# A change to a kernel

A Trainium2 kernel in raw Bass. Each change is traced through the code before it is run; then its result is given, and at the end why.

## The inputs

From the reference program:

~~~python
D_MODEL = 1024
BATCH = 1
SEQ = 512
DEPTH = 1
HEAD_DIM = 64
SCALE = HEAD_DIM ** -0.5
EPS = 1e-6
NEG = -1e30
DIL_PAIRS = ((128, 1), (512, 4), (2048, 16))
N_DIL_GROUPS = len(DIL_PAIRS)
HEADS_A = 8
WIDTH_A = N_DIL_GROUPS * HEADS_A * HEAD_DIM
OUT_A = HEADS_A * HEAD_DIM
ROT_DIM_A = HEAD_DIM // 4
THETA_PARTIAL = 500000.0
HEADS_B_Q = 8
HEADS_B_KV = 2
WIDTH_B_Q = HEADS_B_Q * HEAD_DIM
WIDTH_B_KV = HEADS_B_KV * HEAD_DIM
OUT_B = WIDTH_B_Q
Q_BLOCK = 128
GRID_W = 64
THETA_AXIAL = 10000.0
N_BRANCHES = 2
IN_COLS = 3 * WIDTH_A + WIDTH_B_Q + 2 * WIDTH_B_KV + N_BRANCHES * D_MODEL
N_EXPERTS = 32
TOP_K = 4
D_FF = 1024
SWIGLU_LIMIT = 7.0
SWIGLU_ALPHA = 1.702
EXPERT_BLOCK = 128
DEPTH_2 = 2
CHUNK = 64
NEG_INF = -1e30
N_BRANCH = 3
BR_WIDTH = 512
SGU_BLOCK = 128
SGU_GROUPS = 8
SGU_GROUP_DIM = BR_WIDTH // SGU_GROUPS
MLA_HEADS = 8
MLA_NOPE = 64
MLA_ROPE = 32
MLA_V = 64
MLA_QK = MLA_NOPE + MLA_ROPE
MLA_Q_RANK = 256
MLA_KV_RANK = 128
ROPE_BASE = 10000.0
def setup_inputs(seed=0):
    out = dict(first_inputs(seed))
    for name, value in second_inputs(seed + 1).items():
        if name != "x":
            out[name + "_2"] = value
    return out
def setup_inputs(seed=0):
    import zlib
    import numpy as np
    out = dict(_drawn_inputs(seed))
    spreads = {}
    factors = {'b_gate': 6.055,
     'kn_a': 4.745,
     'qn_b': 3.036,
     'b_gate_up': 3.193,
     'b_down': 3.562,
     'sgu_ln_b_2': 5.314,
     'mla_q_norm_g_2': 5.081,
     'mla_kv_norm_g_2': 3.425}
    for name, (base, spread) in spreads.items():
        noise = np.random.default_rng([zlib.crc32(name.encode()), seed]).standard_normal(out[name].shape)
        drawn = base * np.exp(spread * noise) if base else spread * noise
        out[name] = __import__('jax').numpy.asarray(drawn.astype(out[name].dtype))
    for name, factor in factors.items():
        out[name] = (out[name] * factor).astype(out[name].dtype)
    return out
~~~

## The kernel

This version passes the check below. Parts that the changes do not touch are left out, as marked.

~~~python
from contextlib import ExitStack
import numpy as np
import concourse.bass as bass
from concourse import mybir
P = 128
S = 512
TT = S // P
D = 1024
E = 64
EPS = 1e-6
NEG = -1e30
ATT_SCALE = E ** -0.5
DILATIONS = ((128, 1), (512, 4), (2048, 16))
GRID_W = 64
NE, TOPK = 32, 4
# ... lines 16 to 20 left out
I32 = mybir.dt.int32
U32 = mybir.dt.uint32
ALU = mybir.AluOpType
ACT = mybir.ActivationFunctionType
AX = mybir.AxisListType
# ... lines 26 to 31 left out
def tiled(a):
    return a.reshape(TT, P, -1).transpose(1, 0, 2).reshape(P, -1)
# ... lines 34 to 45 left out
def constant_parts():
# ... lines 47 to 53 left out
    parts = [
        ("ident", np.eye(P)), ("ropeA_c", tiled(ca)), ("ropeA_s", tiled(sa)),
        ("ropeB_c", tiled(np.concatenate([rc, cc], 1))), ("ropeB_s", tiled(np.concatenate([rs, cs], 1))),
        ("ropeM_c", tiled(cm)), ("ropeM_s", tiled(sm)),
# ... lines 58 to 63 stand in the diff
    ]
    return [(n, np.ascontiguousarray(a, dtype=np.float32)) for n, a in parts]
class At(dict):
    def of(self, name):
        return self.get(name, 0)
# ... lines 69 to 71 left out
    def inside(self, i, by):
        c = At(self)
        for k, v in by.items():
            c[k] = self.of(k) + i * v
        return c
def build(nc, A, out):
    ctx = ExitStack()
    with ctx:
        consts = constant_parts()
# ... lines 81 to 87 stand in the diff
        CO = {}
        for n, a in consts:
            CO[n] = off
            off += a.shape[1]
        NCONST = off - CON
        GAINS = off
        off += 512
# ... lines 95 to 102 stand in the diff
        SM = QST + 1536
        GROW = SM + 1024
        BIG = GROW + 1536
        LB = BIG + 6144
        POST = MASKA
        def v(o, n, p=P, p0=0):
            return AR[p0:p0 + p, o:o + n]
        def v2(o, a, b, p=P, p0=0):
            return AR[p0:p0 + p, o:o + a * b].rearrange("p (a b) -> p a b", a=a)
        def v3(o, a, b, c, p=P, p0=0):
            return AR[p0:p0 + p, o:o + a * b * c].rearrange("p (a b c) -> p a b c", a=a, b=b)
        def dyn(o, n, p=P, p0=0):
            return AR[p0:p0 + p, bass.ds(o, n)]
        ident = v(CO["ident"], P)
        x3 = v2(X, TT, D)
        hT = v2(HT, 8, S)
        Wh = [v2(W, 4, 512), v2(W + 2048, 4, 512)]
        names = ("x0_in x1_in x2_in x3_in post_in gains_in const_in mask_in grow_in norm_sq norm_ms norm_sd norm_h tr tr_free "
# ... lines 121 to 127 stand in the diff
                 "bias_rows0 bias_rows1 seen post_ms post_sd "
# ... lines 129 to 135 stand in the diff
            return count + BASE
        def apart(eng, count):
            if not isinstance(count, int):
                eng.sem_inc(SEM["seen"])
        V, AC, G, PE = nc.vector, nc.scalar, nc.gpsimd, nc.tensor
        ENG = {"pe": PE, "act": AC, "dve": V, "pool": G}
        def fence(who, eng, c):
            ENG[who].drain().then_inc(SEM[who + "_done"], 1)
            for other in ("pe", "act", "dve", "pool"):
                if other != who:
                    eng.wait_ge(SEM[other + "_done"], c.of("fence") + 1)
                    apart(eng, c.of("fence") + 1)
            c["fence"] = c.of("fence") + 1
        def sp_after(sp, c):
            for other in ("pe", "act", "dve", "pool"):
                sp.wait_ge(SEM[other + "_done"], c.of("fence"))
                apart(sp, c.of("fence"))
        class Stage:
            def __init__(self, counts, sp=None, pe=None, act=None, dve=None, pool=None, lead=None):
                self.counts = counts
                self.lead = lead
                self.of_sp, self.of_pe, self.of_act, self.of_dve, self.of_pool = sp, pe, act, dve, pool
            def done(self, c):
                c.step(self.counts)
            def sp(self, sp, c):
                c["fence"] = c.of("fence") + 1
                if self.of_sp:
                    self.of_sp(sp, c)
                self.done(c)
            def pe(self, pe, c):
                fence("pe", pe, c)
                if self.of_pe:
                    self.of_pe(pe, c)
                self.done(c)
            def act(self, act, c):
                fence("act", act, c)
                if self.of_act:
                    self.of_act(act, c)
                self.done(c)
            def dve(self, dve, c):
                fence("dve", dve, c)
                if self.of_dve:
                    self.of_dve(dve, c)
                self.done(c)
            def pool(self, pool, c):
                fence("pool", pool, c)
                if self.of_pool:
                    self.of_pool(pool, c)
                self.done(c)
# ... lines 185 to 194 left out
        def tr_out(eng, who, c, k, dst, cnt, m=P):
            eng.wait_ge(SEM["tr"], up(c.of("tr") + k + 1))
            apart(eng, c.of("tr") + k + 1)
            src = PS[0:m, 4 + k % 4, 0:cnt * P].rearrange("p (a t) -> p a t", a=cnt)
            if len(dst.shape) == 4:
                src = src.rearrange("p a (u r) -> p a r u", r=4)
            if who == "act":
                AC.activation(dst, src, ACT.Copy).then_inc(SEM["tr_free"], 1)
            else:
                V.tensor_copy(dst, src).then_inc(SEM["tr_free"], 1)
        def dense_sp(sp, c, k, src):
            T = c.of("T") + k
            for h in range(2):
                for dst, s_ in [src(h)]:
                    if h == 0:
                        sp.wait_ge(SEM["w0_free"], up(T))
                        apart(sp, T)
                    else:
                        sp.wait_ge(SEM["mm"], up(4 * T))
                        apart(sp, 4 * T)
                    sp.dma_start(dst, s_).then_inc(SEM["w0_in" if h == 0 else "w1_in"], 16)
        def dense_pe(pe, c, k, lhsT, kt, ncols, before=None, moving=None):
            T = c.of("T") + k
            for h in range(2):
                pe.wait_ge(SEM["w0_in" if h == 0 else "w1_in"], 16 * T + 16)
                apart(pe, 16 * T + 16)
                for tt in range(TT):
                    if h == 0:
                        pe.wait_ge(SEM["ev"], up(4 * T + tt - 3))
                        apart(pe, 4 * T + tt - 3)
                    elif before:
                        before(tt)
                    if kt == 1:
                        hc = ncols // 2
                        last = PE.matmul(PS[:, tt, h * hc:(h + 1) * hc], lhsT(0, tt), Wh[h][:, 0, 0:hc],
                                         start=True, stop=True)
                    else:
                        for q in range(kt // 2):
                            kk = h * (kt // 2) + q
                            if moving:
                                last = PE.matmul(PS[:, tt], Wh[h][:, q, tt * P:(tt + 1) * P], moving(kk),
                                                 start=(kk == 0), stop=(kk == kt - 1))
                            else:
                                last = PE.matmul(PS[:, tt, 0:ncols], lhsT(kk, tt), Wh[h][:, q, 0:ncols],
                                                 start=(kk == 0), stop=(kk == kt - 1))
                    if h == 1:
                        last.then_inc(SEM["mm"], 1)
                if h == 0:
                    last.then_inc(SEM["w0_free"], 1)
        def unit(c, k, tt):
            return 4 * (c.of("T") + k) + tt + 1
        def rows(ap2d, kt, h, c0, ncols):
            src = ap2d.rearrange("(k p) n -> p k n", p=P)[:, h * (kt // 2):(h + 1) * (kt // 2), bass.ds(c0, ncols)]
            return Wh[h][:, 0:kt // 2, 0:ncols], src
        def in_order(dst, tt):
            return dst.rearrange("p a (u r) -> p a r u", r=4)[:, :, tt]
        def norm_stage(gain, HB, want_h2=False, natural=False, first=False):
            ss = v(SM, 4)
            sd = v(SM + 4, 4)
# ... lines 254 to 262 stand in the diff
                        act.wait_ge(SEM[f"x{tt}_in"], 16)
                    AC.activation(hb[:, tt], x3[:, tt], ACT.Square, accum_out=ss[:, tt:tt + 1]).then_inc(SEM["norm_sq"], 1)
# ... lines 265 to 275 left out
            def dve_(dve, c):
                def mean(tt):
# ... lines 278 to 280 left out
                    V.tensor_scalar(m, m, 1.0 / D, EPS, ALU.mult, ALU.add).then_inc(SEM["norm_ms"], 1)
                dve.wait_ge(SEM["grow_in"], 16 * c.of("grow") + 16)
# ... lines 283 to 293 left out
            def pe_(pe, c):
                if first:
                    pe.wait_ge(SEM["const_in"], 16)
# ... lines 297 to 301 left out
            def lead(sp, c):
# ... lines 303 to 307 left out
        def rotate(dst, src, tc, ts, nh, nb, half, paired=False):
# ... lines 309 to 326 left out
        def qk_tile(k, cfg, prev):
            nh = cfg["nh"]
            def pe_(pe, c):
# ... lines 330 to 335 left out
            def act_(act, c):
# ... lines 337 to 350 left out
            def dve_(dve, c):
                for tt in range(TT):
# ... lines 353 to 367 left out
                    nb, half, tc, ts = cfg["rope"]
                    w = nb * 2 * half
                    rot = st[:, :, 0:w]
                    rotate(rot, rot, v(tc + w * tt, w), v(ts + w * tt, w), nh, nb, half,
                           cfg.get("paired")).then_inc(SEM["qk_ready"], 1)
            return {"pe": pe_, "act": act_, "dve": dve_}
        QKT, VA, QBT, KBT, VB, OA, OB = (BIG + o for o in (0, 12288, 18432, 20480, 20992, 21504, 23552))
        w_in = A["w_in"]
        RA = (1, 8, CO["ropeA_c"], CO["ropeA_s"])
        RB = (2, 16, CO["ropeB_c"], CO["ropeB_s"])
        def pair_ins(tt):
            return [ST[tt][:, a * P:(a + 1) * P] for a in range(4)]
        def dst_pairs(base):
            def dst(c, k, tt):
# ... lines 382 to 389 left out
        cfgKB = {"nh": 2, "ncols": 256, "rope": RB, "cnt": 1,
# ... lines 391 to 394 left out
        QKC = {"tr": 4, "T": 1, "qk_ms": 4, "qk_sd": 4, "qk_ready": 4, "tile": 1}
        def constants():
            def sp_(sp, c):
                for tt in range(TT):
                    sp.dma_start(x3[:, tt], A["x"][0, tt * P:(tt + 1) * P]).then_inc(SEM[f"x{tt}_in"], 16)
                norm_mix.lead(sp, c)
# ... lines 401 to 407 stand in the diff
            first, inner = qk_tile(0, cfgA, None), qk_tile(0, cfgA, cfgA)
            qb, kb = qk_tile(6, cfgQB, cfgA), qk_tile(7, cfgKB, cfgQB)
            def qk_program(who):
                def run(eng, c):
                    if who == "dve":
                        eng.wait_ge(SEM["const_in"], 16)
                        eng.wait_ge(SEM["gains_in"], 16)
                    first[who](eng, c)
                    for i in range(1, 6):
                        inner[who](eng, c.inside(i, QKC))
# ... lines 418 to 430 stand in the diff
            def sp_(sp, c):
                for i in range(1, 6):
# ... lines 433 to 456 stand in the diff
            room = WIDE if wide else S
            tiles_of = [a["W"](i) // P for i in range(TT)]
# ... lines 459 to 469 left out
            def pe_(pe, c):
# ... lines 471 to 509 left out
            def act_(act, c):
# ... lines 511 to 531 left out
            def dve_(dve, c):
# ... lines 533 to 591 left out
        def transpose_stage(items, residues=False):
# ... lines 593 to 605 left out
            def pe_(pe, c):
                for k, tt, q, src, dst in units():
                    tr_pe(pe, c, k, [src[:, tt, (4 * q + a) * P:(4 * q + a + 1) * P] for a in range(4)])
            def dve_(dve, c):
# ... lines 610 to 621 left out
        def merge_stage(B, nbr, yT, w_branch, w_gate, gate_bias, gb_at):
# ... lines 623 to 627 left out
            def lead(sp, c0):
                dense_sp(sp, c0, 0, lambda h: rows(w_branch(c0, 0), 4, h, 0, 512))
            def sp_(sp, c0):
                sp_after(sp, c0)
                sp.dma_start(v(gb_at, nbr * D), gate_bias(c0).partition_broadcast(P)).then_inc(SEM["gb_in"], 16)
                for n in range(0, 2):
                    c = c0.inside(n, KC)
                    for b in range(nbr):
                        if n + b:
                            dense_sp(sp, c, 2 * b, lambda h: rows(w_branch(c0, b), 4, h, n * 512, 512))
                        dense_sp(sp, c, 2 * b + 1, lambda h: rows(w_gate[0](c0), 8, h, n * 512 + w_gate[1] + b * D, 512))
            def pe_(pe, c0):
# ... lines 640 to 644 left out
            def act_(act, c0):
# ... lines 646 to 659 left out
            def dve_(dve, c0):
# ... lines 661 to 664 left out
                for n in range(0, 2):
                    c = c0.inside(n, KC)
                    for b in range(nbr):
# ... lines 668 to 673 left out
                        def apply(tt):
# ... lines 675 to 682 left out
                            V.tensor_tensor(m, m, g, ALU.add).then_inc(SEM["applied"], 1)
# ... lines 684 to 692 left out
        def out_products(mT, w_out):
            def lead(sp, c0):
                dense_sp(sp, c0, 0, lambda h: rows(w_out(c0), 8, h, 0, 512))
            def sp_(sp, c0):
                dense_sp(sp, c0, 1, lambda h: rows(w_out(c0), 8, h, 512, 512))
            def pe_(pe, c0):
# ... lines 699 to 701 left out
        def out_stage(mT, w_out):
            lead, sp_, pe_ = out_products(mT, w_out)
            def dve_(dve, c0):
                for n in range(0, 2):
                    c = c0.inside(n, {"T": 1})
                    for tt in range(TT):
                        dve.wait_ge(SEM["mm"], up(unit(c, 0, tt)))
                        apart(dve, unit(c, 0, tt))
                        xs = dyn(X + tt * D + n * 512, 512)
                        V.tensor_tensor(xs, xs, PS[:, tt], ALU.add).then_inc(SEM["ev"], 1)
            return Stage({"T": 2}, sp=sp_, pe=pe_, dve=dve_, lead=lead)
        R = SC
        GATES, GT, BT = R + 2560, R + 2624, R + 3200
        WR = R + 3712
# ... lines 716 to 721 stand in the diff
                last = PE.matmul(PS[:, bank + n], v(GT + tt * P, P, NE), v(BD + n * 512, 512, NE), start=True, stop=True)
            last.then_inc(SEM["fin_mm"], 1)
        def router_stage():
            lg, mx, ix, e4, idxf = (v2(R, TT, NE), v2(R + 128, TT, 8), v2(R + 160, TT, 8),
                                    v2(R + 192, TT, 4), v2(R + 208, TT, 4))
            oh = v2(R + 256, 16, NE)
            M = v2(R + 768, TT, NE)
            tmp = v2(R + 896, 16, NE)
            posd = v2(R + 1408, TT, NE)
# ... lines 731 to 749 stand in the diff
                                         v2(WR, 8, NE)[:, k], start=(k == 0), stop=(k == 7))
                last.then_inc(SEM["logit_mm"], 1)
                pe.wait_ge(SEM["sel_rdy"], up(1))
# ... lines 753 to 758 left out
                last.then_inc(SEM["pos_mm"], 1)
                pe.wait_ge(SEM["gmat_rdy"], up(1))
                for tt in range(TT):
                    last = PE.transpose(PS[0:NE, 3, tt * P:(tt + 1) * P], Gm[:, tt], ident)
                last.then_inc(SEM["logit_mm"], 1)
                pe.wait_ge(SEM["gt_rdy"], up(1))
# ... lines 765 to 777 stand in the diff
                V.drain()
                for tt in range(TT):
# ... lines 780 to 784 left out
                V.drain().then_inc(SEM["top_rdy"], 1)
# ... lines 786 to 789 left out
                V.drain()
                oh4 = v3(R + 256, TT, 4, NE)
# ... lines 792 to 802 stand in the diff
                V.tensor_reduce(Gm, v3(R + 896, TT, 4, NE).rearrange("p t k e -> p t e k"), AX.X, ALU.add)
                V.drain().then_inc(SEM["gmat_rdy"], 1)
                dve.wait_ge(SEM["pos_mm"], up(1))
# ... lines 806 to 808 left out
                for tt in range(TT):
                    V.tensor_tensor(tmp[:, 4 * tt:4 * tt + 4], oh[:, 4 * tt:4 * tt + 4],
                                    posd[:, tt].unsqueeze(1).to_broadcast([P, 4, NE]), ALU.mult)
                V.drain()
# ... lines 813 to 819 stand in the diff
                V.tensor_copy(cnt, PS[0:1, 2, 0:NE])
                V.drain()
                V.tensor_tensor(t1, cnt.unsqueeze(2).to_broadcast([1, NE, 4]),
                                v(CO["steps"], 4, 1).unsqueeze(1).to_broadcast([1, NE, 4]), ALU.is_gt)
# ... lines 824 to 833 stand in the diff
                V.tensor_tensor(cm2, cmp_, nb.unsqueeze(1).to_broadcast([1, J, NE]), ALU.mult)
                bef, stf, of = v(TAB + 256, J, 1), v(TAB + 320, J, 1), v(TAB + 384, J, 1)
# ... lines 836 to 860 left out
                V.drain()
                V.tensor_copy(v(BE, J, 1).bitcast(I32), bef)
# ... lines 863 to 886 stand in the diff
            HB = P // 2
            def nblocks(eng):
                return eng.value_load(v(NBLK, 1, 1).bitcast(I32), min_val=1, max_val=MAXBLK)
# ... lines 890 to 908 stand in the diff
                for _ in range(6):
                    PE.nop().then_inc(SEM["ch_free"], 1)
                def gather_T(n, free=0):
                    pe.wait_ge(SEM["gathered"], 16 * n)
                    apart(pe, 16 * n)
                    for q in range(8):
                        last = PE.transpose(PS[:, 4 + q // 4, (q % 4) * P:(q % 4 + 1) * P], xg[:, q * P:(q + 1) * P], ident)
                        if q == 0 and free:
                            last.then_inc(SEM["ch_free"], free)
# ... lines 918 to 920 left out
                pe.wait_ge(SEM["bias_added"], up(4))
                gather_T(1)
                with pe.Fori(0, nb) as j:
# ... lines 924 to 926 left out
                    def arrived(q):
                        pe.wait_ge(SEM[f"ch{q}"], 16 * j + 16)
# ... lines 929 to 982 left out
            def act_(act, c):
                act.wait_ge(SEM["table_rdy"], up(1))
                nb = nblocks(act)
                def copy_T(n):
                    act.wait_ge(SEM["xt"], up(n))
                    apart(act, n)
                    AC.activation(v(XT, D), PS[:, 4:6].rearrange("p a b -> p (a b)"), ACT.Copy).then_inc(SEM["xt_free"], 1)
                copy_T(1)
                with act.Fori(0, nb) as j:
# ... lines 992 to 996 left out
                    def rows_ready():
                        act.wait_ge(SEM["ch_free"], up(6 * j + 12))
# ... lines 999 to 1001 left out
                    with act.If(few > 0):
                        for h in range(2):
                            act.wait_ge(SEM["ch_free"], up(6 * j + 8 + 2 * h))
                            apart(act, 6 * j + 8 + 2 * h)
                            AC.activation(v(GU_ + 512 * h, 512), PS[:, 4 + h], ACT.Copy).then_inc(SEM["gu_out"], 1)
# ... lines 1007 to 1010 left out
                        AC.activation(v(Y_ + 512, 512, HB), PS[HB:P, 7], ACT.Copy).then_inc(SEM["y_rdy"], 1)
                    with act.Else():
                        act.sem_inc(SEM["gu_out"], 2)
# ... lines 1014 to 1017 left out
                        AC.activation(y, PS[:, 6:8].rearrange("p a b -> p (a b)"), ACT.Copy).then_inc(SEM["y_rdy"], 1)
            def dve_(dve, c):
                nb = nblocks(dve)
                for tt in range(TT):
# ... lines 1022 to 1031 stand in the diff
                    e = entry(dve, BE, j, NE - 1)
                    here = entry(dve, BCOL, j, LISTS - 1)
                    after = entry(dve, BCOL, j + 2, LISTS - 1)
                    V.tensor_copy(v(BCUR, 16), dyn(BT + e * 16, 16))
                    dve.wait_ge(SEM["gathered"], 16 * j + 32)
                    apart(dve, 16 * j + 32)
                    V.tensor_copy(tok, column(ALLT, after))
                    V.drain().then_inc(SEM["tok_rdy"], 1)
# ... lines 1040 to 1060 left out
                    V.tensor_copy(rsc, column(ALLR, here)).then_inc(SEM["rsc_rdy"], 1)
            def pool_(pool, c):
                G.memset(xg, 0.0)
                G.memset(y, 0.0)
                G.drain()
                pool.wait_ge(SEM["table_rdy"], up(1))
                pool.wait_ge(SEM["h2_out"], 16)
                nb = nblocks(pool)
                def gather(n):
                    pool.wait_ge(SEM["tok_rdy"], up(n))
                    apart(pool, n)
                    G.indirect_dma_start(out=xg, out_offset=None, in_=H2D,
                                         in_offset=bass.IndirectOffsetOnAxis(ap=tok.bitcast(U32), axis=0),
                                         bounds_check=S - 1, oob_is_err=False).then_inc(SEM["gathered"], 16)
# ... lines 1075 to 1078 left out
                def scatter(n):
                    pool.wait_ge(SEM["y_rdy"], up(n))
                    apart(pool, n)
                    pool.wait_ge(SEM["rsc_rdy"], up(n))
                    apart(pool, n)
                    G.indirect_dma_start(out=YD, out_offset=bass.IndirectOffsetOnAxis(ap=rsc.bitcast(U32), axis=0),
                                         in_=y, in_offset=None,
                                         bounds_check=S * TOPK - 1, oob_is_err=False).then_inc(SEM["scattered"], 16)
                def scatter_over(n):
                    pool.wait_ge(SEM["scattered"], 16 * n)
                    apart(pool, 16 * n)
                    pool.sem_inc(SEM["rows_out"])
# ... lines 1091 to 1093 left out
                scatter(1)
                with pool.Fori(1, nb) as j:
                    next_rows(j + 3)
                    scatter_over(j)
                    scatter(j + 1)
                scatter_over(nb)
                pool.wait_ge(SEM["gathered"], nb * 16 + 32)
                apart(pool, nb * 16 + 32)
# ... lines 1102 to 1108 stand in the diff
                                     SEM[f"comb{tt}"], 16)
            def dve_(dve, c):
                for tt in range(TT):
# ... lines 1112 to 1117 left out
        def output_stage():
            def sp_(sp, c):
                sp_after(sp, c)
                sp.dma_start(out.rearrange("b (u r) d -> u (b r) d", r=4), x3).then_inc(SEM["x_out"], 16)
                sp.wait_ge(SEM["x_out"], 16)
# ... lines 1123 to 1127 left out
        def dense_hT(k0, cols, across=()):
            def lead(sp, c):
                dense_sp(sp, c, k0, lambda h: rows(w2(c), 8, h, *cols[0]))
            def sp_(sp, c):
                for k, (c0, n) in enumerate(cols):
                    if k:
                        dense_sp(sp, c, k0 + k, lambda h: rows(w2(c), 8, h, c0, n))
            def pe_(pe, c):
# ... lines 1136 to 1139 left out
        def sgu_stage():
            U, Vv, Z, WS, SCR, ROW = (LB + o for o in (0, 2048, 4096, 6144, 7168, 9216))
            lead, sp0, pe0 = dense_hT(0, [(0, 512), (512, 512), (1024, 512)])
            st = v(SM, 16)
            def sp_(sp, c):
                sp_after(sp, c)
                l = c.of("layer")
                sp.dma_start(v(POST, D), A["post_g_2"][bass.ds(l, 1)].rearrange("o w -> (o w)").partition_broadcast(P)).then_inc(
                    SEM["post_in"], 16)
                if l == 0:
                    norm_pre.lead(sp, c.inside(1, {"layer": 1}))
                sp.dma_start(v2(WS, 8, P), A["sgu_w_T"][bass.ds(l, 1)].rearrange("o s g t -> s (o g) t")).then_inc(SEM["ws_in"], 16)
                sp.dma_start(v(ROW, 1024), A["sgu_ln"][bass.ds(l, 1)].rearrange("o w -> (o w)").partition_broadcast(P)).then_inc(SEM["ws_in"], 16)
                sp.dma_start(v(SM + 32, 8), A["sgu_b_T"][bass.ds(l, 1)].rearrange("o t g -> t (o g)")).then_inc(SEM["ws_in"], 16)
                sp0(sp, c)
            def pe_(pe, c):
# ... lines 1156 to 1162 left out
            def act_(act, c):
# ... lines 1164 to 1184 left out
            def dve_(dve, c):
# ... lines 1186 to 1226 left out
        QM, KV, DN, CQT, CKVT, LROW, MQT, MKT = (LB + o for o in (0, 3072, 8192, 9856, 10880, 11392, 11776, 15872))
        def latent_stages():
            lead, sp0, pe0 = dense_hT(0, [(1536, 416), (1952, 512)], across=(1,))
            st = v(SM, 8)
            dn = v2(DN, TT, 416)
            def sp_(sp, c):
                sp_after(sp, c)
                sp.dma_start(v(LROW, 384), A["mla_norms"][bass.ds(c.of("layer"), 1)].rearrange("o w -> (o w)").partition_broadcast(P)).then_inc(
                    SEM["bdown_in"], 16)
                sp0(sp, c)
            def act_(act, c):
# ... lines 1238 to 1258 left out
            def dve_(dve, c):
# ... lines 1260 to 1286 left out
            def pe_(pe, c):
# ... lines 1288 to 1304 left out
            def act2(act, c):
                for n in range(2):
                    for tt in range(TT):
# ... lines 1308 to 1310 left out
                        dst = v3(QM, TT, 8, 96)[:, tt, 4 * n:4 * n + 4]
# ... lines 1312 to 1327 left out
            def heads():
# ... lines 1329 to 1357 left out
        def chunk_stages():
            c0s = 1952 + 512
            lead, sp0, pe_ = dense_hT(0, [(c0s, 512), (c0s + 512, 512), (c0s + 1024, 512), (c0s + 1536, 512)],
                                across=(0, 1, 3))
            def sp_(sp, c):
                sp0(sp, c)
            def act_(act, c):
# ... lines 1365 to 1374 left out
            def dve_(dve, c):
# ... lines 1376 to 1378 left out
            heads = Stage({"T": 4}, sp=sp_, pe=pe_, act=act_, dve=dve_, lead=lead)
# ... lines 1380 to 1414 left out
        def out_post_stage(mT, w_out, YO):
            lead, products_sp, pe_ = out_products(mT, w_out)
# ... lines 1417 to 1419 left out
            def sp_(sp, c):
                products_sp(sp, c)
            def act_(act, c):
                for n in range(2):
                    for tt in range(TT):
                        act.wait_ge(SEM["mm"], up(unit(c, n, tt)))
                        apart(act, unit(c, n, tt))
                        AC.activation(yo[:, tt, n * 512:(n + 1) * 512], PS[:, tt], ACT.Copy)
                        AC.activation(v(YO + 4096 + 2048 * n + 512 * tt, 512), PS[:, tt], ACT.Square,
                                      accum_out=sq[:, 4 * n + tt:4 * n + tt + 1]).then_inc(SEM["ev"], 1)
# ... lines 1430 to 1433 left out
            def dve_(dve, c):
                dve.wait_ge(SEM["post_in"], 16 * c.of("layer") + 16)
                for tt in range(TT):
                    s_ = st[:, tt:tt + 1]
                    dve.wait_ge(SEM["ev"], up(unit(c, 1, tt)))
# ... lines 1439 to 1441 left out
                    V.tensor_scalar(s_, s_, 1.0 / D, EPS, ALU.mult, ALU.add).then_inc(SEM["post_ms"], 1)
# ... lines 1443 to 1447 left out
                    V.drain()
                    V.tensor_tensor(x3[:, tt], x3[:, tt], yo[:, tt], ALU.add)
# ... lines 1450 to 1456 stand in the diff
            (lambda c: w_in, 5376), lambda c: A["b_gate"], BIG + 16384)
        out_1 = out_stage(mT, lambda c: A["w_out"])
        norm_ffn = norm_stage(lambda c: A["norm_ffn_g"], BIG, want_h2=True)
# ... lines 1460 to 1481 left out
        def _(sp):
            c = At()
# ... lines 1484 to 1490 stand in the diff
            merge_1.sp(sp, c)
            route.lead(sp, c)
# ... lines 1493 to 1523 left out
        def _(pe):
            c = At()
# ... lines 1526 to 1532 stand in the diff
            turn_merged_1.pe(pe, c)
            out_1.pe(pe, c)
# ... lines 1535 to 1554 left out
        @block.scalar
        def _(act):
            c = At()
# ... lines 1558 to 1564 stand in the diff
            turn_merged_1.act(act, c)
            out_1.act(act, c)
            norm_ffn.act(act, c)
# ... lines 1568 to 1586 left out
        @block.vector
        def _(dve):
            c = At()
# ... lines 1590 to 1596 stand in the diff
            turn_merged_1.dve(dve, c)
            out_1.dve(dve, c)
            norm_ffn.dve(dve, c)
# ... lines 1600 to 1619 left out
        def _(pool):
            c = At()
            for n in names:
                if n not in FROM_ZERO:
                    pool.sem_inc(SEM[n], BASE)
# ... lines 1625 to 1631 stand in the diff
            turn_merged_1.pool(pool, c)
            out_1.pool(pool, c)
            norm_ffn.pool(pool, c)
# ... lines 1635 to 1653 left out
def lay_out(inputs):
# ... lines 1655 to 1670 left out
    m["rel_rows"] = f["ca_rel_bias_2"][:, :, np.minimum(r + P - cc, 128) + 128].reshape(16, P, 256)
    gate_up = f["w_gate_up"].reshape(NE, 8, P, 4, 512)[:, :, :, [0, 2, 1, 3]].transpose(0, 3, 2, 1, 4)
    down = f["w_down"].reshape(NE, 2, 4, P, D).transpose(0, 1, 3, 2, 4)
# ... lines 1674 to 1682 stand in the diff
    from concourse.bass_utils import run_bass_kernel_spmd
    nc = bacc.Bacc("TRN2", target_bir_lowering=False, num_devices=1)
    m = lay_out(inputs)
    A = {k: nc.dram_tensor(f"in_{k}", a.shape, mybir.dt.from_np(a.dtype), kind="ExternalInput").ap() for k, a in m.items()}
# ... lines 1687 to 1690 left out
~~~

## The check

Each version is built for the chip and then run in the instruction-level simulator with its race detector on. The run must end, and the outputs must be finite and agree with the reference within bounds. A version can fail by a data race, a semaphore race, a deadlock, NaN or inf, wrong values, a read of memory that it has not written, or a refusal by the build. The simulator fills memory that was never written with NaN and refuses most reads of bytes that still belong to an earlier tile.

## Change 1, to the kernel above

~~~diff
--- before.py
+++ after.py
@@ -58,6 +58,7 @@
         ("chunk_mask", np.concatenate([np.zeros((P, S - P)), chunk], 1)), ("zeros", np.zeros((P, S))),
         ("before", (r[:, None] < r[None, :]) * 1.0), ("ones", np.ones((P, P))),
         ("tril_T", (r[:, None] <= r[None, :]) * 1.0),
+        ("iota_p", np.tile(np.arange(P), (P, 1))), ("slot1", tiled(np.arange(S * TOPK)) + 1),
         ("iota_e", np.tile(np.arange(NE), (P, 1))),
         ("iota_j", np.tile(np.arange(MAXBLK + 2), (P, 1))),
         ("steps", np.tile(np.arange(TOPK) * P, (P, 1))),
@@ -81,7 +82,6 @@
         AR = ctx.enter_context(nc.sbuf_tensor("arena", [P, 53200], F32))
         PS = ctx.enter_context(nc.psum_tensor("banks", [P, 8, 512], F32))
         H2D = nc.dram_tensor("h2_rows", [S, D], F32, kind="Internal").ap()
-        LIST = nc.dram_tensor("expert_lists", [S * NE, 1], I32, kind="Internal").ap()
         YD = nc.dram_tensor("expert_rows", [S * TOPK, D], F32, kind="Internal").ap()
         X, HT, W, CON = 0, 4096, 8192, 12288
         off = CON
@@ -95,8 +95,6 @@
         MASKA = off
         MW = TT * WIDE
         off += MW // 2
-        RVAL = off
-        off += 16
         SC = off
         PTS = SC + 3072
         QST = PTS + 1536
@@ -121,7 +119,7 @@
                  "w0_in w1_in w0_free mm ev qk_ms qk_sd qk_ready "
                  "biased qk sm p_rdy normed pt_rdy pt_free pv o_done "
                  "gb_in sig_in sig_out applied "
-                 "h2_out logit_mm top_rdy top_exp sel_rdy pos_mm addr_rdy list_in listed lists_in gathered gmat_rdy table_rdy "
+                 "h2_out logit_mm top_rdy top_exp sel_rdy pos_mm addr_rdy listed gathered gmat_rdy table_rdy "
                  "slot_in ch0 ch1 ch2 ch3 ch4 ch5 ch_free xt xt_free gu_rdy gu_out act_g sig_g act_rdy rows_out "
                  "y_rdy rsc_rdy tok_rdy scattered bdown_in comb0 comb1 comb2 comb3 gt_rdy bias_added fin_mm x_out "
                  "ws_in ws_rdy sgu_mm sgu_in ln_sd lat_ms lat_sd lat_rdy "
@@ -129,7 +127,7 @@
                  "pe_done act_done dve_done pool_done").split()
         SEM = {n: ctx.enter_context(nc.semaphore(n)) for n in names}
         BASE = 16
-        FROM_ZERO = set("x0_in x1_in x2_in x3_in post_in gains_in const_in mask_in grow_in w0_in w1_in h2_out gb_in list_in listed lists_in gathered slot_in ch0 ch1 ch2 "
+        FROM_ZERO = set("x0_in x1_in x2_in x3_in post_in gains_in const_in mask_in grow_in w0_in w1_in h2_out gb_in gathered slot_in ch0 ch1 ch2 "
                         "ch3 ch4 ch5 scattered bdown_in comb0 comb1 comb2 comb3 x_out ws_in bias_rows0 "
                         "bias_rows1 seen pe_done act_done dve_done pool_done".split())
         def up(count):
@@ -254,9 +252,13 @@
             hb = v2(HB, TT, D)
             def sp_(sp, c):
                 if want_h2:
+                    sp_after(sp, c)
                     sp.wait_ge(SEM["norm_h"], up(c.of("norm_h") + 4))
                     apart(sp, c.of("norm_h") + 4)
                     sp.dma_start(H2D.rearrange("(t p) d -> p t d", p=P), hb).then_inc(SEM["h2_out"], 16)
+                    for q in range(1, 6):
+                        sp.dma_start(v(BIG + 4096 * q, 4096), A["w_experts"][0, q]).then_inc(SEM[f"ch{q}"], 16)
+                    sp.wait_ge(SEM["h2_out"], 16)
             def act_(act, c):
                 def square(tt):
                     if first:
@@ -401,7 +403,6 @@
                 sp.dma_start(v(CON, NCONST), A["consts"]).then_inc(SEM["const_in"], 16)
                 heads_1.lead(sp, c)
                 sp.dma_start(v(GAINS, 512), A["qk_gains"].partition_broadcast(P)).then_inc(SEM["gains_in"], 16)
-                sp.dma_start(v(RVAL, 16).bitcast(I32), A["assignment"]).then_inc(SEM["mask_in"], 16)
                 sp.dma_start(v(MASKA, MW // 2).bitcast(BF16), A["masks"]).then_inc(SEM["mask_in"], 16)
             return Stage({}, sp=sp_)
         def project_first():
@@ -418,13 +419,21 @@
                     qb[who](eng, c)
                     kb[who](eng, c)
                     if who == "pe":
-                        for tt in range(TT):
+                        def turn_keys(tt):
                             eng.wait_ge(SEM["qk_ready"], up(c.of("qk_ready") + 28 + tt + 1))
-                            apart(eng, c.of("qk_ready") + 28 + tt + 1)
                             tr_pe(eng, c, 28 + tt, cfgKB["ins"](tt))
+                        for i in range(3):
+                            dense_pe(eng, c, 8 + i, lambda kk, tt: hT[:, kk, tt * P:(tt + 1) * P], 8, 512,
+                                     None if i else turn_keys)
                     if who == "act":
-                        for tt in range(TT):
-                            tr_out(eng, "act", c, 28 + tt, cfgKB["dst"](c, 7, tt), 1)
+                        for i in range(3):
+                            for tt in range(TT):
+                                if i == 0:
+                                    tr_out(eng, "act", c, 28 + tt, cfgKB["dst"](c, 7, tt), 1)
+                                eng.wait_ge(SEM["mm"], up(unit(c, 8 + i, tt)))
+                                AC.activation(v(VA + tt * 1536 + i * 512, 512), PS[:, tt], ACT.Copy).then_inc(SEM["ev"], 1)
+                    if who == "dve":
+                        eng.wait_ge(SEM["mask_in"], 16)
                 return run
             def lead(sp, c):
                 dense_sp(sp, c, 0, lambda h: rows(w_in, 8, h, 0, 512))
@@ -433,24 +442,11 @@
                     dense_sp(sp, c.inside(i, QKC), 0, lambda h: rows(w_in, 8, h, i * 512, 512))
                 dense_sp(sp, c, 6, lambda h: rows(w_in, 8, h, 4608, 512))
                 dense_sp(sp, c, 7, lambda h: rows(w_in, 8, h, 5120, 256))
-            heads = Stage({k: 8 * n for k, n in QKC.items()}, sp=sp_, pe=qk_program("pe"), act=qk_program("act"),
-                  dve=qk_program("dve"), lead=lead)
-            def v_sp(sp, c):
-                for i in range(0, 3):
-                    dense_sp(sp, c.inside(i, {"T": 1}), 0, lambda h: rows(w_in, 8, h, i * 512 + 3072, 512))
-            def v_pe(pe, c):
-                for i in range(0, 3):
-                    dense_pe(pe, c.inside(i, {"T": 1}), 0, lambda kk, tt: hT[:, kk, tt * P:(tt + 1) * P], 8, 512)
-            def v_act(act, c):
-                for i in range(0, 3):
-                    ci = c.inside(i, {"T": 1})
-                    for tt in range(TT):
-                        act.wait_ge(SEM["mm"], up(unit(ci, 0, tt)))
-                        apart(act, unit(ci, 0, tt))
-                        AC.activation(dyn(VA + tt * 1536 + i * 512, 512), PS[:, tt], ACT.Copy).then_inc(SEM["ev"], 1)
-            def v_dve(dve, c):
-                dve.wait_ge(SEM["mask_in"], 32)
-            return heads, Stage({"T": 3}, sp=v_sp, pe=v_pe, act=v_act, dve=v_dve)
+                for i in range(3):
+                    dense_sp(sp, c, 8 + i, lambda h: rows(w_in, 8, h, i * 512 + 3072, 512))
+            counts = {k: 8 * n for k, n in QKC.items()}
+            counts["T"] = 11
+            return Stage(counts, sp=sp_, pe=qk_program("pe"), act=qk_program("act"), dve=qk_program("dve"), lead=lead)
         def attention(a):
             wide = a.get("wide")
             units = 4 * TT
@@ -716,6 +712,7 @@
         TAB = QST
         LISTS = TT * NE
         BD = MASKA
+        ALLR, ALLT, TOK = W + 3840, W + 3840 + TT * NE, W + 3839
         BE, BCOL, NBLK, FEW = SM + 64, SM + 128, SM + 192, SM + 256
         def down_biases(tt, bank):
             for n in range(2):
@@ -731,19 +728,19 @@
             Gm = v2(R + 1536, TT, NE)
             addrf = v(R + 1664, 16)
             addr = v(R + 1696, 16).bitcast(I32)
+            at_p, at_b = v(R + 1760, 16).bitcast(I32), v(R + 1776, 16).bitcast(I32)
+            row_f, blk_f = v(R + 1808, 16), v(R + 1824, 16)
+            rows_at = v2(W, 16, P)
+            slots = v3(HT, 16, TT, NE)
             brow = v(R + 1728, NE)
             gates = v2(GATES, TT, 4)
-            sent = v(R + 3968, S * NE // P).bitcast(I32)
             def lead(sp, c):
                 sp.dma_start(v2(WR, 8, NE), A["w_router"].rearrange("(k p) e -> p k e", p=P)).then_inc(SEM["slot_in"], 16)
                 sp.dma_start(brow, A["b_router"].partition_broadcast(P)).then_inc(SEM["slot_in"], 16)
-                sp.dma_start(sent, A["nobody"]).then_inc(SEM["slot_in"], 16)
                 sp.dma_start(v(BT, 512), A["b_gate_up_T"]).then_inc(SEM["slot_in"], 16)
                 sp.dma_start(v(BD, D, NE), A["b_down"]).then_inc(SEM["bdown_in"], 16)
-                sp.wait_ge(SEM["slot_in"], 64)
-                sp.dma_start(LIST.rearrange("(p n) o -> p (n o)", p=P), sent).then_inc(SEM["list_in"], 16)
             def pe_(pe, c):
-                pe.wait_ge(SEM["slot_in"], 64)
+                pe.wait_ge(SEM["slot_in"], 48)
                 for tt in range(TT):
                     for k in range(8):
                         last = PE.matmul(PS[:, 0, tt * NE:(tt + 1) * NE], hT[:, k, tt * P:(tt + 1) * P],
@@ -765,13 +762,19 @@
                 pe.wait_ge(SEM["bdown_in"], 16)
                 down_biases(0, 4)
                 down_biases(1, 6)
+                for a_ in range(16):
+                    if a_ % 4 == 0:
+                        pe.wait_ge(SEM["addr_rdy"], up(a_ // 4 + 1))
+                    last = PE.matmul(PS[:, 0, 0:LISTS], rows_at[:, a_], slots[:, a_].rearrange("p b e -> p (b e)"),
+                                     start=(a_ == 0), stop=(a_ == 15))
+                last.then_inc(SEM["listed"], 1)
             def act_(act, c):
                 act.wait_ge(SEM["top_rdy"], up(1))
                 AC.activation(e4, e4, ACT.Exp).then_inc(SEM["top_exp"], 1)
                 act.wait_ge(SEM["logit_mm"], up(2))
                 AC.activation(v(GT, S, NE), PS[0:NE, 3], ACT.Copy).then_inc(SEM["gt_rdy"], 1)
             def dve_(dve, c):
-                dve.wait_ge(SEM["slot_in"], 64)
+                dve.wait_ge(SEM["slot_in"], 48)
                 dve.wait_ge(SEM["logit_mm"], up(1))
                 V.tensor_tensor(lg, PS[:, 0, 0:TT * NE].rearrange("p (t e) -> p t e", t=TT),
                                 brow.unsqueeze(1).to_broadcast([P, TT, NE]), ALU.add)
@@ -792,11 +795,11 @@
                 V.tensor_reduce(M, oh4.rearrange("p t k e -> p t e k"), AX.X, ALU.add)
                 V.drain().then_inc(SEM["sel_rdy"], 1)
                 dve.wait_ge(SEM["top_exp"], up(1))
-                V.tensor_reduce(v(R + 1792, 4), e4, AX.X, ALU.add)
-                V.drain()
-                V.reciprocal(v(R + 1792, 4), v(R + 1792, 4))
-                V.drain()
-                V.tensor_tensor(gates, e4, v(R + 1792, 4).unsqueeze(2).to_broadcast([P, TT, 4]), ALU.mult)
+                V.tensor_reduce(v(R + 1800, 4), e4, AX.X, ALU.add)
+                V.drain()
+                V.reciprocal(v(R + 1800, 4), v(R + 1800, 4))
+                V.drain()
+                V.tensor_tensor(gates, e4, v(R + 1800, 4).unsqueeze(2).to_broadcast([P, TT, 4]), ALU.mult)
                 V.drain()
                 V.tensor_tensor(tmp, oh, v(GATES, 16).unsqueeze(2).to_broadcast([P, 16, NE]), ALU.mult)
                 V.drain()
@@ -813,7 +816,22 @@
                 V.tensor_reduce(addrf, tmp, AX.X, ALU.add)
                 V.drain()
                 V.tensor_copy(addr, addrf)
-                V.drain().then_inc(SEM["addr_rdy"], 1)
+                V.drain()
+                V.tensor_scalar(at_p, addr, 5, P - 1, ALU.logical_shift_right, ALU.bitwise_and)
+                V.tensor_scalar(at_b, addr, 12, None, ALU.logical_shift_right)
+                V.drain()
+                V.tensor_copy(row_f, at_p)
+                V.tensor_copy(blk_f, at_b)
+                V.drain()
+                for b in range(TT):
+                    V.scalar_tensor_tensor(v(R + 1856 + 16 * b, 16), blk_f, float(b), v(CO["slot1"], 16), ALU.is_equal, ALU.mult)
+                V.drain()
+                for b in range(TT):
+                    V.tensor_tensor(slots[:, :, b], oh, v(R + 1856 + 16 * b, 16).unsqueeze(2).to_broadcast([P, 16, NE]), ALU.mult)
+                for tt in range(TT):
+                    V.tensor_tensor(rows_at[:, 4 * tt:4 * tt + 4], v(CO["iota_p"], P).unsqueeze(1).to_broadcast([P, 4, P]),
+                                    row_f[:, 4 * tt:4 * tt + 4].unsqueeze(2).to_broadcast([P, 4, P]), ALU.is_equal)
+                    V.drain().then_inc(SEM["addr_rdy"], 1)
                 J = MAXBLK + 2
                 cnt, nb, cum = v(TAB, NE, 1), v(TAB + 32, NE, 1), v(TAB + 64, NE, 1)
                 t1 = v(TAB + 96, 4 * NE, 1).rearrange("p (e b) -> p e b", e=NE)
@@ -824,10 +842,12 @@
                 V.drain()
                 V.tensor_reduce(nb, t1, AX.X, ALU.add)
                 V.drain()
+                V.tensor_scalar(nb, nb, 1.0, None, ALU.max)
+                V.drain()
                 V.tensor_tensor_scan(cum, v(CO["ones"], NE, 1), nb, 0.0, ALU.mult, ALU.add)
                 V.drain()
-                cmp_ = AR[0:1, HT:HT + J * NE].rearrange("p (j e) -> p j e", j=J)
-                cm2 = AR[0:1, HT + 2048:HT + 2048 + J * NE].rearrange("p (j e) -> p j e", j=J)
+                cmp_ = AR[0:1, HT + 2048:HT + 2048 + J * NE].rearrange("p (j e) -> p j e", j=J)
+                cm2 = AR[0:1, W + 2048:W + 2048 + J * NE].rearrange("p (j e) -> p j e", j=J)
                 V.tensor_tensor(cmp_, cum.unsqueeze(1).to_broadcast([1, J, NE]),
                                 v(CO["iota_j"], J, 1).unsqueeze(2).to_broadcast([1, J, NE]), ALU.is_le)
                 V.drain()
@@ -863,24 +883,27 @@
                 V.tensor_copy(v(BCOL, J, 1).bitcast(I32), of)
                 V.tensor_copy(v(NBLK, 1, 1).bitcast(I32), cum[:, NE - 1:NE])
                 V.drain().then_inc(SEM["table_rdy"], 1)
-            def pool_(pool, c):
-                pool.wait_ge(SEM["addr_rdy"], up(1))
-                pool.wait_ge(SEM["list_in"], 16)
-                for a_ in range(16):
-                    G.indirect_dma_start(out=LIST, out_offset=bass.IndirectOffsetOnAxis(ap=addr.bitcast(U32)[:, a_:a_ + 1], axis=0),
-                                         in_=v(RVAL, 16).bitcast(I32)[:, a_:a_ + 1], in_offset=None).then_inc(SEM["listed"], 16)
-                pool.wait_ge(SEM["listed"], 16 * 16)
-            return Stage({}, pe=pe_, act=act_, dve=dve_, pool=pool_, lead=lead)
+                nobody = v(R + 256, LISTS)
+                dve.wait_ge(SEM["listed"], up(1))
+                V.tensor_scalar(nobody, PS[:, 0, 0:LISTS], 0.0, float(1 << 20), ALU.is_equal, ALU.mult)
+                V.drain()
+                V.scalar_tensor_tensor(v(R + 384, LISTS), PS[:, 0, 0:LISTS], -1.0, nobody, ALU.add, ALU.add)
+                V.drain()
+                V.tensor_copy(v(ALLR, LISTS).bitcast(I32), v(R + 384, LISTS))
+                V.drain()
+                V.tensor_scalar(v(ALLT, LISTS).bitcast(I32), v(ALLR, LISTS).bitcast(I32), 2, None, ALU.logical_shift_right)
+                V.drain()
+                V.tensor_copy(v(TOK, 1).bitcast(I32), v(ALLT, 1).bitcast(I32)).then_inc(SEM["tok_rdy"], 1)
+            return Stage({}, pe=pe_, act=act_, dve=dve_, lead=lead)
         XG, XT, AT_, Y_, GS_, US_, SG_ = HT, HT + 1024, HT + 2048, W, W + 1024, W + 1536, W + 2048
         GU_ = HT + 3072
-        RSC, TOK, BCUR, ALLR, ALLT = W + 2561, W + 2562, W + 2564, W + 2592, W + 2592 + TT * NE
+        RSC, BCUR = W + 2561, W + 2564
         ch = [v2(BIG + 4096 * q, 8, 512) for q in range(4)] + [v2(BIG + 4096 * q, 4, D) for q in (4, 5)]
         def expert_stage():
             xg, y = v(XG, D), v(Y_, D)
             xT = v2(XT, 8, P)
             aT = v2(AT_, 8, P)
             rsc, tok = (v(o, 1).bitcast(I32) for o in (RSC, TOK))
-            lists, tokens_of = (v(o, LISTS).bitcast(I32) for o in (ALLR, ALLT))
             def column(at, col):
                 return AR[:, bass.ds(col + at, 1)].bitcast(I32)
             J = MAXBLK + 2
@@ -890,19 +913,19 @@
             def entry(eng, at, j, hi):
                 return eng.value_load(AR[0:1, bass.ds(j + at, 1)].bitcast(I32), min_val=0, max_val=hi)
             def sp_(sp, c):
-                sp.wait_ge(SEM["listed"], 16 * 16)
+                sp.dma_start(v(BIG, 4096), A["w_experts"][0, 0]).then_inc(SEM["ch0"], 16)
                 sp_after(sp, c)
                 norm_pre.lead(sp, c)
-                sp.dma_start(lists.rearrange("p (b e) -> p b e", e=NE),
-                             LIST.rearrange("(b p e) o -> p b (e o)", p=P, e=NE)).then_inc(SEM["lists_in"], 16)
                 sp.wait_ge(SEM["table_rdy"], up(1))
                 nb = nblocks(sp)
-                with sp.Fori(0, nb) as j:
+                with sp.Fori(1, nb) as j:
                     e = entry(sp, BE, j, NE - 1)
                     for q in range(6):
                         sp.wait_ge(SEM["ch_free"], up(6 * j + q + 1))
                         apart(sp, 6 * j + q + 1)
                         sp.dma_start(v(BIG + 4096 * q, 4096), A["w_experts"][bass.ds(e, 1), q].rearrange("o p n -> p (o n)")).then_inc(SEM[f"ch{q}"], 16)
+                sp.wait_ge(SEM["ch_free"], up(6 * nb + 6))
+                sp.wait_ge(SEM["scattered"], 16 * nb)
             def pe_(pe, c):
                 pe.wait_ge(SEM["table_rdy"], up(1))
                 nb = nblocks(pe)
@@ -1022,10 +1045,6 @@
                     dve.wait_ge(SEM["fin_mm"], up(tt + 1))
                     V.tensor_tensor(x3[:, tt], x3[:, tt], PS[:, (2 * tt + 4) % 8:(2 * tt + 4) % 8 + 2].rearrange("p a b -> p (a b)"),
                                     ALU.add).then_inc(SEM["bias_added"], 1)
-                dve.wait_ge(SEM["lists_in"], 16)
-                V.tensor_scalar(tokens_of, lists, 2, None, ALU.logical_shift_right)
-                V.drain()
-                V.tensor_copy(tok, column(ALLT, entry(dve, BCOL, 0, LISTS - 1))).then_inc(SEM["tok_rdy"], 1)
                 dve.wait_ge(SEM["gathered"], 16)
                 V.tensor_copy(tok, column(ALLT, entry(dve, BCOL, 1, LISTS - 1))).then_inc(SEM["tok_rdy"], 1)
                 with dve.Fori(0, nb) as j:
@@ -1102,7 +1121,6 @@
             return Stage({}, sp=sp_, pe=pe_, act=act_, dve=dve_, pool=pool_)
         def combine_stage():
             def sp_(sp, c):
-                sp_after(sp, c)
                 for tt in range(TT):
                     sp.dma_start(v(BIG + 4096 * tt, 4096),
                                  YD[tt * 512:(tt + 1) * 512, :].rearrange("(p k) d -> p (k d)", k=4)).then_inc(
@@ -1450,7 +1468,7 @@
             return Stage({"T": 2, "post_ms": 4, "post_sd": 4}, sp=sp_, pe=pe_, act=act_, dve=dve_, lead=lead)
         load = constants()
         norm_mix = norm_stage(lambda c: A["norm_mix_g"], BIG, first=True)
-        heads_1, values_1 = project_first()
+        heads_1 = project_first()
         dilated, grouped = attention_first()
         merge_1, turn_merged_1, mT = merge_stage(
             BIG, 2, [v2(OA, 4, S), v2(OB, 4, S)], lambda c, b: A["w_proj_a"] if b == 0 else A["w_proj_b"],
@@ -1484,7 +1502,6 @@
             load.sp(sp, c)
             norm_mix.sp(sp, c)
             heads_1.sp(sp, c)
-            values_1.sp(sp, c)
             merge_1.lead(sp, c)
             dilated.sp(sp, c)
             grouped.sp(sp, c)
@@ -1526,7 +1543,6 @@
             load.pe(pe, c)
             norm_mix.pe(pe, c)
             heads_1.pe(pe, c)
-            values_1.pe(pe, c)
             dilated.pe(pe, c)
             grouped.pe(pe, c)
             merge_1.pe(pe, c)
@@ -1558,7 +1574,6 @@
             load.act(act, c)
             norm_mix.act(act, c)
             heads_1.act(act, c)
-            values_1.act(act, c)
             dilated.act(act, c)
             grouped.act(act, c)
             merge_1.act(act, c)
@@ -1590,7 +1605,6 @@
             load.dve(dve, c)
             norm_mix.dve(dve, c)
             heads_1.dve(dve, c)
-            values_1.dve(dve, c)
             dilated.dve(dve, c)
             grouped.dve(dve, c)
             merge_1.dve(dve, c)
@@ -1625,7 +1639,6 @@
             load.pool(pool, c)
             norm_mix.pool(pool, c)
             heads_1.pool(pool, c)
-            values_1.pool(pool, c)
             dilated.pool(pool, c)
             grouped.pool(pool, c)
             merge_1.pool(pool, c)
@@ -1674,9 +1687,6 @@
     m["w_experts"] = cat([gate_up.reshape(NE, 4, P, 4096), down.reshape(NE, 2, P, 4096)], 1)
     m["consts"] = cat([a for _, a in constant_parts()], 1)
     m["masks"] = window_masks().astype(mybir.dt.np(BF16))
-    t = np.arange(S).reshape(TT, P)
-    m["assignment"] = (t.T[:, :, None] * TOPK + np.arange(TOPK)).reshape(P, 16).astype(np.int32)
-    m["nobody"] = np.full((P, S * NE // P), 1 << 20, np.int32)
     return {k: np.ascontiguousarray(a) for k, a in m.items()}
 def kernel(**inputs):
     import concourse.bacc as bacc
~~~

### Trace

1. Hunks in order.
- Constants gain `iota_p` (128 columns) and `slot1` (16). `LIST` (DRAM) and `RVAL` (16 columns) go.
- Names: `list_in`, `lists_in` go; `listed` leaves `FROM_ZERO`.
- `norm_stage` with `want_h2`: adds `sp_after`, five DMAs into BIG+4096*q (q=1..5, `ch1..ch5`), and a wait on `h2_out`.
- `constants`: the assignment DMA on `mask_in` goes.
- `project_first`: the value products become units T=8..10 of the heads stage; act writes VA.
- Router: `slots` at HT, `rows_at` at W, PE products into bank 0, `listed`; DVE builds ALLR, ALLT, TOK; pool part removed; `nb` raised to at least 1; `cmp_`, `cm2` moved.
- Expert: `ch0` DMA before `sp_after`; SP loop from 1; end waits on `ch_free`, `scattered`; DVE list loading removed.
- Combine: `sp_after` removed. `values_1` removed on all five engines, inputs dropped.

2. Constants. `tiled(np.arange(S * TOPK))` reshapes 2048 values to [4,128,4], then [128,16]: entry (p, 4tt+k) is 4(128tt+p)+k, plus 1. That equals the removed `assignment` value plus one. Columns grow by 144-16=128 (512 bytes); the arena's other widths are partly left out, so the total cannot be formed.

3. Value units. Does PE deadlock at T=8? For h=0, `before` is not called; it waits `ev` up to 4T+tt-3, which are the evictions of unit 7. At h=1, tt=0, `turn_keys` waits `qk_ready` 28+1, which DVE produces from unit 7 without any value product. Act then meets `tr_out` 28, then `mm` of unit 8. PE issues the transpose before the product that raises `mm`, so the orders agree. SP supplies k=8..10 and `counts["T"] = 11` matches 8+3. VA is BIG+12288..18432 and does not meet QKT (BIG..12288) or QBT (BIG+18432). The lost fence is replaced by the next stage's fence. One stage fewer is counted on all five engines.

4. `mask_in`. One DMA of 16 remains and DVE waits 16. Other waiters, if any, are left out.

5. Router index arithmetic. The removed read `"(b p e) o -> p b (e o)"` gives addr = b*4096+p*32+e. New: `at_p` = (addr>>5)&127, `at_b` = addr>>12. These match. First trip a_=0 has row one-hot [128,128] against slots [128,128]; a_=15 stops the group. Each destination receives one nonzero addend, at most 2048, so bank 0 holds id+1 or 0. Zero becomes -1+2^20=1048575; shifted by 2 it is 262143, above `S - 1`, and 1048575 is above `S * TOPK - 1`. Both bounds skip it. The scalar_tensor_tensor takes one PSUM input, within the Trainium skill's limit of one.

6. Router memory. Do `slots` destroy hT while PE reads it? DVE has passed `logit_mm` up(1), after the logits. `slots` end at HT+2048, where `cmp_` begins. `rows_at` ends at W+2048, where `cm2` begins. The width of `cm2` is J*32; for it to reach TOK at W+3839, J would need to be 56. Blocks total at most about 47, so this appears to fit, although `MAXBLK` is left out. ALLT ends at W+4096=CON. Scratch: `at_b` ends at R+1792, denominators 1800..1804, `row_f` 1808..1824, `blk_f` 1824..1840, four blocks 1856..1920: disjoint.

7. Router order. PE waits `addr_rdy` up(1), up(2), up(3), up(4) for a_=0,4,8,12; DVE raises it four times, each after a drain following the rows, with all slots earlier. DVE waits `listed` up(1) after `table_rdy`. PE's needs before that (`gt_rdy`, `bdown_in`) do not depend on DVE's wait. DVE has read the logits from bank 0 before `addr_rdy`, and reads the bank again only after `listed`. No collision and no cycle.

8. First block. `nb` of at least 1 makes block 0 belong to expert 0, column 0, even when that expert is empty. So TOK from ALLT column 0 and prefetched `w_experts[0, q]` are the right data. `tok_rdy` number 1 now comes from the router, numbers 2 and onward as before.

9. SP loop and combine. With j=1, q=0 the wait is up(7): six nops plus the first release of block 0. At j=nb-1, q=5 it is up(6nb). The final up(6nb+6) equals the count act also awaits at its last trip (6j+12). `scattered` reaches 16nb after `scatter(nb)`. Combine overwrites BIG..BIG+16384, chunks 0 to 3, after both. These two new register waits have no `apart` between them; what the builder would do about that is not stated, so nothing rests on it.

10. Early chunks 1..5. The DMAs cover BIG+4096..BIG+24576. `sp_after` in `norm_ffn` requires each engine's drain on entering that stage, so merge and out readers are finished. hb is BIG..BIG+4096 and is not touched. This closes for q=1..5.

11. Chunk 0. `sp.dma_start(v(BIG, 4096), A["w_experts"][0, 0])` stands before `sp_after(sp, c)`. BIG..BIG+4096 is exactly `hb = v2(HB, TT, D)` of `norm_stage(..., BIG, want_h2=True)`. Who still reads hb? The H2D DMA does, and the wait `h2_out` 16 closes that one. The other reader is PE: the stage's result hT is the transpose of the normalised rows, which `norm_h` announces and which the H2D store takes from hb. The transposing lines themselves are left out.

12. Does anything order SP after those PE reads? SP's last waits are: `sp_after` in `norm_ffn`, met when PE *enters* that stage; `norm_h` + 4, met when the rows are written, which is also what PE waits for before reading; `h2_out`, completion of a DMA that has the same cause. The router's `Stage.sp` has no `of_sp` and merely does `c["fence"] = c.of("fence") + 1`. The expert's `Stage.sp` adds one more, still without a wait. Then the DMA is issued. No wait on `tr`, `tr_free`, `logit_mm` or a later PE fence precedes it.

13. Could the DMA's own duration order it? The store of 2 MiB and PE's 32 transposes both start from `norm_h`; the former ending says nothing of the latter. The Trainium skill states that engines run in parallel and synchronise only through semaphores. In the earlier code the chunk 0 DMA stood behind `listed`, the expert-stage `sp_after` and `table_rdy`, each downstream of PE's transposes. Those orders no longer precede it.

14. Ranking. The list arithmetic, bank use and counts close. The chunk 0 write over hb against PE's reads has no ordering edge, and holds on any schedule for a detector that judges by ordering. The remaining doubt is the unseen transpose lines of `norm_stage` and whether some unseen SP line carries a wait. The forecast is a data race in SBUF at BIG..BIG+4096.

Verdict before the run: it fails with a data race (chance of passing: 33 in 100).

### Result

The version failed with a data race.

~~~text
RaceCondition: Single-core race (core 0)
WRITE(arena) without proper synchronization with prior op READ(arena) which is PE instruction #1557, but this WRITE is only synchronized with PE instructions through #1556. The current op is SDMA packets on HWDGE queue of SP (qSPDynamicHW) engines 0,1,2,3,4,5,6,7,8,9,10,11,12,13,14,15 (#62 on engine 0).
Prior Instruction I-2560 :  PE Matmult wait:S[tr_free]>=61 out=[dt.float32@banks_set+2048:[[4096, 128], [1, 128]]] in=[dt.float32@arena_set+12288:[[53200, 128], [1, 128]], dt.float32@arena_set+25702:[[53200, 128], [1, 128]]] start_tensor_calc=True stop_tensor_calc=True is_transpose=True tile_size=(128, 128) tile_position=(0, 0) 
Current Instruction I-166 :  SP DMACopy wait:S[h2_out]>=16 out=[dt.float32@arena_set+25702:[[53200, 128], [1, 4096]]] in=[dt.float32@in_w_experts_set:[[4096, 128], [1, 4096]]] queue=qSPDynamicHW mode=Copy oob_is_err=True cce_op=AluOpType.bypass single_packet=False ant_dge_precooked=True  update:S[ch0]+=16
~~~

## Trying a fix

Steps 11 and 12 found this fault. I-166 is the `ch0` DMA, ordered only by `h2_out`>=16; I-2560, PE #1557, still reads `hb` at 25702, which is BIG. A repair must put PE's transposes before the DMA; `logit_mm` does so without giving up the early load.

~~~diff
--- before.py
+++ after.py
@@ -914,4 +914,5 @@
                 return eng.value_load(AR[0:1, bass.ds(j + at, 1)].bitcast(I32), min_val=0, max_val=hi)
             def sp_(sp, c):
+                sp.wait_ge(SEM["logit_mm"], up(1))
                 sp.dma_start(v(BIG, 4096), A["w_experts"][0, 0]).then_inc(SEM["ch0"], 16)
                 sp_after(sp, c)
~~~

The first `logit_mm` increment sits on PE's last logit product, behind every transpose of `hb` in PE's order, so the chunk 0 write is covered. The second increment follows the counted one on PE, so it is no semaphore race. The router's inputs are requested in `route.lead`, before this wait, so no cycle appears. The race may have hidden later faults in the list products, the SP loop's final register waits or the combine; traced counts there agree. Chance of passing: 84 in 100.

The patched version passed the check.

The run confirms that the wait on `logit_mm` closes the race and that no later fault fails the check; the patched version was not run on a chip. It cures the fault, and gives up only chunk 0's overlap with the transposes and logit products. Correction: "ordered only by `h2_out`>=16" is too narrow, since SP had also passed `norm_h` and the new `sp_after` of `norm_ffn`. That the wait covers every transpose of `hb` rests partly on left-out lines: the transposing lines of `norm_stage` and the PE line that runs the router stage are not printed. The message shows one of those reads, and the patched run reports none as unordered.

## Why change 1 failed

A DMA that overwrites a buffer has to be ordered after every read of the data it replaces. `norm_h` and `h2_out` follow the rows' writers and the store; neither follows PE. Before the change, the chunk 0 load came after the expert stage's `sp_after`. The Trainium skill's architecture page has engines synchronise only through semaphores and calls unsynchronised concurrent access to the same memory a real hazard, so on a chip PE could transpose expert weights in place of the normalised rows.

The trace in hindsight. The forecast was right, and by the true cause. Steps 11 and 12 decided it. Step 11 had to leave the transposing lines open; the message shows one of those reads. Step 6 rested on an unseen `MAXBLK`: J of 56 is indeed the first to reach W+3839, and the patched version passes with that layout. Step 9 left open the two final register waits without `apart`; the failing run stops earlier, but the patched version keeps both and passes, so they do not fail this check.

To carry over. When a prefetch is moved ahead of a stage fence, list every reader of the destination's old data, including engines whose reads share a cause with the awaited semaphore, and find for each an order that puts it before the DMA. A store's completion says nothing of PE's reads of the same buffer when the two only share a cause, as they share `norm_h` here.
